# Retention decode read of the sample states regrouped into wide matmuls with a pick matrix, and the GLA chunk-state matmuls reordered

A Trainium2 kernel in raw Bass, reviewed for correctness before it was run.

## The reference

~~~python
import jax, jax.numpy as jnp
from jax import lax
import numpy as np
D_MODEL = 1024
BATCH = 1
SEQ = 512
DEPTH = 1
DEC_BATCH = 8
DEC_SEQ = 4
PAST_LEN = 4096
PAGE_SIZE = 128
RET_HEADS = 4
RET_DK = 128
RET_DV = 128
GLA_HEADS = 4
GLA_DK = 64
GLA_DV = 128
GLA_GATE_RANK = 16
GLA_GATE_TAU = 16.0
D_FF = 2816
CONV_WIDTH = 3
CHUNK = 64
ROPE_BASE = 10000.0
EPS = 1e-6
SPLIT_SIZES = (RET_HEADS * RET_DK, RET_HEADS * RET_DK, RET_HEADS * RET_DV, RET_HEADS * RET_DV,
               GLA_HEADS * GLA_DK, GLA_HEADS * GLA_DK, GLA_HEADS * GLA_DV, GLA_HEADS * GLA_DV,
               GLA_GATE_RANK, D_MODEL, D_MODEL)
D_IN = (2 * RET_HEADS * RET_DK + 2 * RET_HEADS * RET_DV + 2 * GLA_HEADS * GLA_DK
        + 2 * GLA_HEADS * GLA_DV + GLA_GATE_RANK + 2 * D_MODEL)
kernel_name = 'hybrid_retention_gla_convffn_step'
def rmsnorm(x, g):
    xf = x.astype(jnp.float32)
    y = xf * lax.rsqrt(jnp.mean(xf * xf, axis=-1, keepdims=True) + EPS)
    return (y * g.astype(jnp.float32)).astype(x.dtype)
def group_rmsnorm(o, g):
    B, L, H, dv = o.shape
    of = o.astype(jnp.float32)
    y = of * lax.rsqrt(jnp.mean(of * of, axis=-1, keepdims=True) + EPS)
    y = y.reshape(B, L, H * dv) * g.astype(jnp.float32)
    return y.astype(o.dtype)
def rotary(t, pos):
    half = t.shape[-1] // 2
    inv = ROPE_BASE ** (-jnp.arange(half, dtype=jnp.float32) / half)
    ang = pos[:, None] * inv[None, :]
    cos = jnp.cos(ang)[None, :, None, :]
    sin = jnp.sin(ang)[None, :, None, :]
    tf = t.astype(jnp.float32)
    t1, t2 = tf[..., :half], tf[..., half:]
    out = jnp.concatenate([t1 * cos - t2 * sin, t1 * sin + t2 * cos], axis=-1)
    return out.astype(t.dtype)
def chunked_gated_linear(q, k, v, log_a, s0):
    B, L, H, dk = q.shape
    dv = v.shape[-1]
    C = CHUNK if L % CHUNK == 0 else L
    n = L // C
    def to_chunks(t):
        return t.astype(jnp.float32).reshape(B, n, C, H, t.shape[-1]).transpose(1, 0, 3, 2, 4)
    qc, kc, vc, ac = to_chunks(q), to_chunks(k), to_chunks(v), to_chunks(log_a)
    mask = jnp.tril(jnp.ones((C, C), dtype=bool))
    def step(S, inp):
        qi, ki, vi, ai = inp
        b = jnp.cumsum(ai, axis=2)
        b_last = b[:, :, -1:, :]
        q_dec = qi * jnp.exp(b)
        k_dec = ki * jnp.exp(-b)
        scores = jnp.einsum('bhid,bhjd->bhij', q_dec, k_dec)
        scores = jnp.where(mask, scores, 0.0)
        o = (jnp.einsum('bhij,bhjv->bhiv', scores, vi)
             + jnp.einsum('bhid,bhdv->bhiv', q_dec, S))
        k_tail = ki * jnp.exp(b_last - b)
        S_new = (jnp.exp(b_last[:, :, 0, :])[..., None] * S
                 + jnp.einsum('bhjd,bhjv->bhdv', k_tail, vi))
        return S_new, o
    S, o = lax.scan(step, s0.astype(jnp.float32), (qc, kc, vc, ac))
    o = o.transpose(1, 0, 3, 2, 4).reshape(B, L, H, dv)
    return o.astype(v.dtype), S.astype(s0.dtype)
def causal_dwconv(u, prev, w, b):
    L = u.shape[1]
    ext = jnp.concatenate([prev.astype(u.dtype), u], axis=1)
    out = b + ext[:, 0:L] * w[0]
    for i in range(1, CONV_WIDTH):
        out = out + ext[:, i:i + L] * w[i]
    return out, ext[:, -(CONV_WIDTH - 1):]
def split_cols(p):
    outs, start = [], 0
    for s in SPLIT_SIZES:
        outs.append(p[..., start:start + s])
        start += s
    return outs
def layer(x, pos, s_ret, s_gla, conv_prev, ln1, w_in, w_gate_up, b_gate_up, g_ret, g_gla,
          w_ret_out, w_gla_out, w_o, ln2, w_up, conv_w, conv_b, w_down):
    B, L, _ = x.shape
    n = rmsnorm(x, ln1)
    proj = n @ w_in
    rq, rk, rv, rg, gq, gk, gv, gg, ga, m_r, m_g = split_cols(proj)
    rq = rotary(rq.reshape(B, L, RET_HEADS, RET_DK), pos)
    rk = rotary(rk.reshape(B, L, RET_HEADS, RET_DK), pos) * (RET_DK ** -0.5)
    rv = rv.reshape(B, L, RET_HEADS, RET_DV)
    log_gamma = jnp.log(1.0 - 2.0 ** (-5.0 - jnp.arange(RET_HEADS, dtype=jnp.float32)))
    log_g = jnp.broadcast_to(log_gamma[None, None, :, None], (B, L, RET_HEADS, RET_DK))
    o_r, s_ret_new = chunked_gated_linear(rq, rk, rv, log_g, s_ret)
    y_r = (group_rmsnorm(o_r, g_ret) * jax.nn.silu(rg)) @ w_ret_out
    z = (ga @ w_gate_up + b_gate_up).astype(jnp.float32)
    log_a = (jax.nn.log_sigmoid(z) / GLA_GATE_TAU).reshape(B, L, GLA_HEADS, GLA_DK)
    gq = gq.reshape(B, L, GLA_HEADS, GLA_DK) * (GLA_DK ** -0.5)
    gk = gk.reshape(B, L, GLA_HEADS, GLA_DK)
    gv = gv.reshape(B, L, GLA_HEADS, GLA_DV)
    o_g, s_gla_new = chunked_gated_linear(gq, gk, gv, log_a, s_gla)
    y_g = (group_rmsnorm(o_g, g_gla) * jax.nn.silu(gg)) @ w_gla_out
    mix = jax.nn.sigmoid(m_r) * y_r + jax.nn.sigmoid(m_g) * y_g
    h = x + mix @ w_o
    n2 = rmsnorm(h, ln2)
    up = n2 @ w_up
    u, vv = up[..., :D_FF], up[..., D_FF:]
    uc, conv_tail = causal_dwconv(u, conv_prev, conv_w, conv_b)
    h = h + (jax.nn.gelu(uc, approximate=False) * vv) @ w_down
    return h, s_ret_new, s_gla_new, conv_tail
def setup_inputs(seed: int = 0) -> dict:
    key = jax.random.key(seed)
    ks = jax.random.split(key, 24)
    f32 = jnp.float32
    def nrm(k, shape, scale):
        return jax.random.normal(k, shape, f32) * scale
    def gain(k, shape):
        return 1.0 + 0.02 * jax.random.normal(k, shape, f32)
    return {
        'x_prompt': nrm(ks[0], (BATCH, SEQ, D_MODEL), 1.0),
        'x_sample': nrm(ks[1], (DEC_BATCH, DEC_SEQ, D_MODEL), 1.0),
        'state_ret': nrm(ks[2], (DEPTH, DEC_BATCH, RET_HEADS, RET_DK, RET_DV), 0.3),
        'state_gla': nrm(ks[3], (DEPTH, DEC_BATCH, GLA_HEADS, GLA_DK, GLA_DV), 0.3),
        'cache_conv': nrm(ks[4], (DEPTH, DEC_BATCH, CONV_WIDTH - 1, D_FF), 1.0),
        'ln1': gain(ks[5], (DEPTH, D_MODEL)),
        'w_in': nrm(ks[6], (DEPTH, D_MODEL, D_IN), D_MODEL ** -0.5),
        'w_gate_up': nrm(ks[7], (DEPTH, GLA_GATE_RANK, GLA_HEADS * GLA_DK), GLA_GATE_RANK ** -0.5),
        'b_gate_up': nrm(ks[8], (DEPTH, GLA_HEADS * GLA_DK), 0.1),
        'g_ret': gain(ks[9], (DEPTH, RET_HEADS * RET_DV)),
        'g_gla': gain(ks[10], (DEPTH, GLA_HEADS * GLA_DV)),
        'w_ret_out': nrm(ks[11], (DEPTH, RET_HEADS * RET_DV, D_MODEL), (RET_HEADS * RET_DV) ** -0.5),
        'w_gla_out': nrm(ks[12], (DEPTH, GLA_HEADS * GLA_DV, D_MODEL), (GLA_HEADS * GLA_DV) ** -0.5),
        'w_o': nrm(ks[13], (DEPTH, D_MODEL, D_MODEL), D_MODEL ** -0.5),
        'ln2': gain(ks[14], (DEPTH, D_MODEL)),
        'w_up': nrm(ks[15], (DEPTH, D_MODEL, 2 * D_FF), D_MODEL ** -0.5),
        'conv_w': nrm(ks[16], (DEPTH, CONV_WIDTH, D_FF), CONV_WIDTH ** -0.5),
        'conv_b': nrm(ks[17], (DEPTH, D_FF), 0.02),
        'w_down': nrm(ks[18], (DEPTH, D_FF, D_MODEL), D_FF ** -0.5),
        'ln_f': gain(ks[19], (D_MODEL,)),
    }
def reference(x_prompt, x_sample, state_ret, state_gla, cache_conv, ln1, w_in, w_gate_up,
              b_gate_up, g_ret, g_gla, w_ret_out, w_gla_out, w_o, ln2, w_up, conv_w, conv_b,
              w_down, ln_f):
    Bp, Lp, _ = x_prompt.shape
    Ls = x_sample.shape[1]
    dt = x_prompt.dtype
    pos_p = jnp.arange(Lp, dtype=jnp.float32)
    pos_s = PAST_LEN + jnp.arange(Ls, dtype=jnp.float32)
    hp, hs = x_prompt, x_sample
    rp, rs, gp, gs, cp, cs = [], [], [], [], [], []
    for l in range(DEPTH):
        wl = (ln1[l], w_in[l], w_gate_up[l], b_gate_up[l], g_ret[l], g_gla[l], w_ret_out[l],
              w_gla_out[l], w_o[l], ln2[l], w_up[l], conv_w[l], conv_b[l], w_down[l])
        zr = jnp.zeros((Bp, RET_HEADS, RET_DK, RET_DV), dt)
        zg = jnp.zeros((Bp, GLA_HEADS, GLA_DK, GLA_DV), dt)
        zc = jnp.zeros((Bp, CONV_WIDTH - 1, D_FF), dt)
        hp, sr_p, sg_p, cv_p = layer(hp, pos_p, zr, zg, zc, *wl)
        hs, sr_s, sg_s, cv_s = layer(hs, pos_s, state_ret[l], state_gla[l], cache_conv[l], *wl)
        rp.append(sr_p); rs.append(sr_s)
        gp.append(sg_p); gs.append(sg_s)
        cp.append(cv_p); cs.append(cv_s)
    y_prompt = rmsnorm(hp, ln_f)
    y_sample = rmsnorm(hs, ln_f)
    return (y_prompt, y_sample, jnp.stack(rp), jnp.stack(rs), jnp.stack(gp), jnp.stack(gs),
            jnp.stack(cp), jnp.stack(cs))
_drawn_inputs = setup_inputs
def setup_inputs(seed=0):
    import zlib
    import numpy as np
    out = dict(_drawn_inputs(seed))
    spreads = {}
    factors = {'g_ret': 8.0, 'g_gla': 8.0, 'ln2': 2.74, 'conv_b': 5.473, 'ln_f': 2.84}
    for name, (base, spread) in spreads.items():
        noise = np.random.default_rng([zlib.crc32(name.encode()), seed]).standard_normal(out[name].shape)
        drawn = base * np.exp(spread * noise) if base else spread * noise
        out[name] = __import__('jax').numpy.asarray(drawn.astype(out[name].dtype))
    for name, factor in factors.items():
        out[name] = (out[name] * factor).astype(out[name].dtype)
    return out
~~~

## The kernel before

This version passed the check below.

Parts that the change does not touch are left out, as marked.

~~~python
from contextlib import ExitStack
import numpy as np
import concourse.bass as bass
from concourse import mybir
F32 = mybir.dt.float32
F32R = mybir.dt.float32r
U32 = mybir.dt.uint32
ALU = mybir.AluOpType
ACT = mybir.ActivationFunctionType
P = 128
D_MODEL, SEQ, DEC_BATCH, DEC_SEQ, PAST_LEN = 1024, 512, 8, 4, 4096
HEADS, RET_DK, DV, GLA_DK, RANK = 4, 128, 128, 64, 16
D_FF, CONV_WIDTH, CHUNK, EPS = 2816, 3, 64, 1e-6
NS = DEC_BATCH * DEC_SEQ
NT = SEQ + NS
HALF = NT // 2
NJ = SEQ // P
NC = SEQ // CHUNK
KD = D_MODEL // P
KF = D_FF // P
UC = 256
EXT = 2 + SEQ + DEC_BATCH * (DEC_SEQ + 2)
CONV = EXT - 2
RQ, RK, RV, RG, GQ, GK, GV, GG, GA, MR = 0, 512, 1024, 1536, 2048, 2304, 2560, 3072, 3584, 3600
MG = MR + D_MODEL
HEAD_UNITS = [("gq", GQ), ("gk", GK), ("ga", GA), ("gv", GV), ("gv", GV + UC), ("rq", RQ), ("rq", RQ + UC),
              ("rk", RK), ("rk", RK + UC), ("rv", RV), ("rv", RV + UC), ("gg", GG), ("gg", GG + UC),
              ("rg", RG), ("rg", RG + UC)]
U_GA = 2
U_GATE = len(HEAD_UNITS)
GATES = [("gate", 0, 0), ("gate", 1, 0), ("out", None, 0)]
for _q in range(1, 4):
    GATES += [("four", 0, _q), ("three", 0, _q), ("four", 1, _q), ("three", 1, _q), ("out", None, _q)]
U_BLOCK = U_GATE + 3
U_WO = U_GATE + len(GATES)
U_UP = U_WO + 4
UPS = []
for _i in range(KF // 2):
    UPS += [("u", _i)] + ([("four", _i), ("three", _i)] if 1 <= _i <= 8 else [("v", _i)])
U_DOWN = U_UP + len(UPS)
UP_BLOCKS = range(1, 9)
KH = KF // 2
MD = 4
RING = 5
PARTS = 7 * MD
V_LN1, V_LN2, V_LNF, V_GRET, V_GGLA, V_CW, V_CB = 0, 8, 16, 24, 28, 32, 32 + 3 * KF
NV = V_CB + KF
C1_ID, C1_ONE, C1_EPS, C1_N = 0, 128, 256, 264
C2_DS, C2_QD, C2_TL, C2_TLS, C2_BM, C2_U, C2_U4, C2_N = 0, 128, 256, 260, 264, 272, 400, 432
def constants():
    f = np.float32
    c1 = np.zeros((P, C1_N), f)
    c1[:, C1_ID:C1_ID + P] = np.eye(P)
    c1[:, C1_ONE:C1_ONE + P] = 1.0
    c1[:, C1_EPS] = EPS
    c2 = np.zeros((P, C2_N), np.float64)
    gamma = 1.0 - 2.0 ** (-5.0 - np.arange(HEADS))
    scale = RET_DK ** -0.5
    s = np.arange(NS)
    same = (s[:, None] // DEC_SEQ == s[None, :] // DEC_SEQ) & (s[:, None] <= s[None, :])
    j = np.arange(P)
    chunk = (j[:, None] // CHUNK == j[None, :] // CHUNK) & (j[:, None] <= j[None, :])
    decay = np.zeros((P, HEADS, 2, P))
    for h in range(HEADS):
        c2[:NS, C2_DS + NS * h:C2_DS + NS * (h + 1)] = same * gamma[h] ** (s[None, :] - s[:, None]) * scale
        c2[:, C2_QD + NS * h:C2_QD + NS * (h + 1)] = gamma[h] ** (s % DEC_SEQ + 1)
        c2[:, C2_TL + h] = gamma[h] ** (P - 1 - j) * scale
        c2[:NS, C2_TLS + h] = gamma[h] ** (DEC_SEQ - 1 - s % DEC_SEQ) * scale
        gap = j[None, :] - j[:, None]
        decay[:, h, 0] = np.where(gap >= 0, gamma[h] ** np.maximum(gap, 0) * scale, 0.0)
        decay[:, h, 1] = gamma[h] ** (j + 1)[None, :]
    c2[:3 * NS, C2_BM:C2_BM + DEC_BATCH] = np.tile(s[:, None] // DEC_SEQ == np.arange(DEC_BATCH)[None, :], (3, 1))
    c2[:, C2_U:C2_U + P] = chunk / 16.0
    c2[:NS, C2_U4:C2_U4 + NS] = same / 16.0
    half = RET_DK // 2
    inv = (10000.0 ** (-(np.arange(half, dtype=f) / f(half)).astype(np.float64))).astype(f)
    pos = np.concatenate([np.arange(SEQ), PAST_LEN + s % DEC_SEQ]).astype(f)
    ang = (inv[:, None] * pos[None, :]).astype(f).astype(np.float64)
    rope = np.stack([np.concatenate([np.cos(ang), np.cos(ang)]), np.concatenate([-np.sin(ang), np.sin(ang)])], 1)
    return c1, c2.astype(f), decay.astype(f), rope.astype(f)
def gamma(h, n):
    return float((1.0 - 2.0 ** (-5.0 - h)) ** n)
class Steps:
    def __init__(self, eng, sem):
        self.eng, self.sem, self.n, self.off = eng, sem, 0, 0
    def did(self, ins):
        ins.then_inc(self.sem, 1)
        self.n += 1
    def wait(self):
        self.eng.wait_ge(self.sem, self.off + self.n)
# ... lines 91 to 96 left out
PSUM_STEPS = ("rstd1", "vec", "cache", "v", "z", "zs", "b", "kt", "gs", "gt", "gu", "gx", "go", "gw", "gn", "rk", "rs", "ro", "rw", "rp", "rn")
def middle_order():
    after = {
# ... lines 100 to 109 left out
        (12, 0): [("gn", 3), ("rsq", 0)],
        (12, 1): [("ro", 1), ("sl", 0), ("sl", 1), ("sl", 2), ("y1", 0), ("y1", 1)],
        (13, 0): [("rs", 2), ("rp", 2), ("ri", 0), ("y1", 2)],
        (13, 1): [("ro", 2), ("sl", 3), ("sl", 4), ("sl", 5), ("y1", 3), ("y2", 1)],
        (14, 0): [("y2", 2), ("y2", 3), ("y1", 4)],
        (14, 1): [("rn", 3), ("sl", 6), ("sl", 7), ("ri", 3), ("y2", 5), ("y1", 6), ("y1", 7), ("y2", 6), ("y2", 7)],
    }
    within = {
        (3, 0): {6: [("za",)]}, (3, 1): {2: [("zs",), ("la",)]},
        (7, 0): {2: [("gx", 0)], 5: [("gy", 0), ("gw", 0)]}, (7, 1): {3: [("gw", 1)]},
        (9, 1): {2: [("gx", 1)], 5: [("gy", 1), ("gw", 2)]},
        (10, 1): {4: [("gw", 3), ("rk", 0), ("gi", 0)]}, (11, 0): {4: [("rs", 0), ("rp", 0), ("gi", 1)]},
        (11, 1): {2: [("v", 7)], 4: [("ro", 0)]}, (12, 0): {4: [("gn", 2), ("rk", 1), ("gsq", 3), ("gi", 2)]},
        (12, 1): {4: [("rs", 1), ("rp", 1), ("gi", 3)]},
# ... lines 124 to 146 left out
def build(nc, A, O):
    USE = aux_uses()
    ORDER = middle_order()
    ctx = ExitStack()
    base = (nc.sbuf_base + 31) // 32 * 32
    T = NT * 4
    def at(name, shape, off, dt=F32):
        return nc.alloc_sbuf_tensor_at(name, shape, dt, offset=base + off)
    UB = KD * UC * 4
# ... lines 156 to 164 left out
    AB = KH * P * 4
# ... lines 166 to 180 left out
    R = o + T
# ... lines 182 to 185 left out
    VB = (NJ + 1) * HEADS * DV * 4
# ... lines 187 to 191 left out
    C = vr_o + VB
# ... lines 193 to 203 left out
    s0g = at("s0g", [P, DEC_BATCH, DV], g); g += 4096
    ktn = at("ktn", [P, NJ, P], g); g += 2048
    kts = at("kts", [NS, P], g); g += 512
    gvm = at("gvm", [3 * NS, DEC_BATCH, DV], g, F32R); g += 4096
    bcum, ebp, ebm, etl = (at(n, [P, NT], g + i * T) for i, n in enumerate(("bcum", "ebp", "ebm", "etl")))
    g += 4 * T
# ... lines 210 to 213 left out
    o += 2 * T
    s0r = [at(f"s0r{i}", [P, DEC_BATCH, DV], o + i * 4096) for i in range(2)]
    ga = at("ga", [2 * RANK + 1, NT], o)
    wg = at("wg", [2 * RANK + 1, 256], o + T)
# ... lines 218 to 227 left out
    rsc = at("rsc", [P, NJ, P], o)
    rsp = at("rsp", [P, NJ - 1, DV], o + NJ * P * 4)
    mx = [at(f"mx{i}", [P, NT], o + i * T) for i in range(2)]
    o += 5120
# ... lines 232 to 235 left out
    grs2 = [grs, at("grs1", [P, NT], C + 11 * T)]
    o += 2 * T
    c2 = at("c2", [P, C2_N], o)
    o = (o + C2_N * 4 + 31) // 32 * 32
    pt = at("pt", [P, KF, 18], o)
    qbs = at("qbs", [P, 2, NS], o + (KF * 18 * 4 + 31) // 32 * 32 + P * 4)
    k3 = at("k3", [3 * NS, P], o + (KF * 18 * 4 + 31) // 32 * 32, F32R)
    gv3 = at("gv3", [3 * NS, DV], o_sc + 2 * T, F32R)
    END = o + (KF * 18 * 4 + 31) // 32 * 32 + P * 4 + 2 * NS * 4
    assert base + END <= nc.sbuf_usable_end, (base + END, nc.sbuf_usable_end)
    rkn = at("rkn", [P, NJ, P], vg_o)
    rks = at("rks", [NS, P], vg_o + 2048)
    rvm = at("rvm", [3 * NS, DEC_BATCH, DV], vg_o + 2560, F32R)
    rv3 = at("rv3", [3 * NS, DV], vg_o + 7424, F32R)
    assert 7424 + DV * 4 <= VB
    rqs = at("rqs", [P, NS], vg_o + 6656)
    rss = at("rss", [NS, NS], vg_o + 6784)
    rst = at("rst", [P, DV], vg_o + 6912)
    rqd = at("rqd", [P, NJ - 1, P], vg_o + 7936)
    assert 7936 + (NJ - 1) * P * 4 <= VB
    mhi = at("mhi", [P, KD, NT], R, F32R)
    mlo = at("mlo", [P, KD, NT], R + KD * T, F32R)
    gsig = at("gsig", [P, 4, NT], vr_o)
    assert R + 2 * KD * T <= vr_o
    tsum, tlow = ([[(at(n + "0", [P, 4, HALF], C + 16 * T, dt), 4)], [(at(n + "1", [P, 4, HALF], C + 18 * T, dt), 4)],
                   [(at(n + "2", [P, 4, HALF], o_rope, dt), 4)],
                   [(at(n + "3", [P, 3, HALF], C + 20 * T, dt), 3), (at(n + "3b", [P, 1, HALF], vr_o + 4 * T, dt), 1)]]
                  for n, dt in (("tsum", F32), ("tlow", F32R)))
    assert C + 20 * T + 3 * HALF * 4 <= o_sc and vr_o + 4 * T + HALF * 4 <= C
    thigh = [[(at("thigh0", [P, 4, HALF], R + 6 * T, F32R), 4)], [(at("thigh1", [P, 4, HALF], R + 14 * T, F32R), 4)],
             [(nhi[:, 0:4, HALF:NT], 4)], [(nlo[:, 0:4, HALF:NT], 4)]]
# ... lines 267 to 269 left out
    g_sums = nc.dram_tensor("g_sums", [P, 2, 3, 4, 4 * P], F32).ap()
    gact = at("gact", [P, KF, NT], R)
    BB = KH * HALF * 4
    bhi = [at(f"bhi{s}", [P, KH, HALF], R + KF * T + 2 * s * BB, F32R) for s in range(2)]
    blo = [at(f"blo{s}", [P, KH, HALF], R + KF * T + (2 * s + 1) * BB, F32R) for s in range(2)]
    TB = R + KF * T + 2 * BB
    HB = HALF * 4
# ... lines 277 to 283 left out
    v_sums = nc.dram_tensor("v_sums", [P, len(UP_BLOCKS), 4, 4 * P], F32).ap()
    first.append(at("first2", [P, KH, P], R + KF * T + 3 * BB))
    w_sums = nc.dram_tensor("w_sums", [4, P, KH, MD * P], F32).ap()
# ... lines 287 to 289 left out
    cb = at("cb", [P, EXT], f + 2272)
    seqs = ext[:, 2 + SEQ:EXT].rearrange("p (b t) -> p b t", t=DEC_SEQ + 2)
    conv_seqs = cb[:, 2 + SEQ:EXT].rearrange("p (b t) -> p b t", t=DEC_SEQ + 2)[:, :, 0:DEC_SEQ]
    gl = [at(f"gl{i}", [P, NT], f + 4544 + i * T) for i in range(2)]
    assert f + 4544 + 2 * T <= o
# ... lines 295 to 304 left out
    mm = ctx.enter_context(nc.psum_tensor("mm", [P, 4, 512], F32))
    ax = ctx.enter_context(nc.psum_tensor("ax", [P, 4, 512], F32))
# ... lines 307 to 315 left out
    def sem(name):
        return ctx.enter_context(nc.semaphore(name))
# ... lines 318 to 345 left out
    finb_ready = sem("finb_ready")
    ones_row, masks_clear = sem("ones_row"), sem("masks_clear")
    z_abs, ln_done, la_ready = sem("z_abs"), sem("ln_done"), sem("la_ready")
    b_gap, decays, qkd_ready = sem("b_gap"), sem("decays"), sem("qkd_ready")
    s0g_in, s0g_out, gst_out = map(sem, ("s0g_in", "s0g_out", "gst_out"))
    gvm_ready, rvm_ready = sem("gvm_ready"), sem("rvm_ready")
    qbs_ready = sem("qbs_ready")
    k3_high, k3_ready = sem("k3_high"), sem("k3_ready")
    osq_done, o_ready = sem("osq_done"), sem("o_ready")
    swapped, qk_ready = sem("swapped"), sem("qk_ready")
    dec_in = [sem(f"dec_in{i}") for i in range(2)]
    s0r_in = [sem(f"s0r_in{i}") for i in range(2)]
    s0r_out = [sem(f"s0r_out{i}") for i in range(2)]
    rst_out = sem("rst_out")
    rqd_ready = sem("rqd_ready")
    silu_done, y_prod, y_hi, y_lo = map(sem, ("silu_done", "y_prod", "y_hi", "y_lo"))
    vs_begun = [sem(f"vs_begun{i}") for i in range(4)]
    vs_done = [sem(f"vs_done{i}") for i in range(4)]
    gs_begun = [sem(f"gs_begun{i}") for i in range(4)]
    gs_done = [sem(f"gs_done{i}") for i in range(4)]
    ghi_part, glo_part = sem("ghi_part"), sem("glo_part")
    t_first, t_made, t_hi, t_lo = map(sem, ("t_first", "t_made", "t_hi", "t_lo"))
    block_done, block_kept, block_added, block_scaled = map(sem, ("block_done", "block_kept", "block_added", "block_scaled"))
    gate_done, m_sum, m_hi, m_lo = map(sem, ("gate_done", "m_sum", "m_hi", "m_lo"))
    ext_prev, ext_saved = sem("ext_prev"), sem("ext_saved")
    cb_first, conv_done, gelu_done, gl_scaled = map(sem, ("cb_first", "conv_done", "gelu_done", "gl_scaled"))
    fin_ready, conv_out, y_done, y_done_a, y_out, y_out_a = map(
        sem, ("fin_ready", "conv_out", "y_done", "y_done_a", "y_out", "y_out_a"))
    block = ctx.enter_context(nc.Block())
    HALVES = (slice(0, HALF), slice(HALF, NT))
    PAIR = (slice(0, GLA_DK), slice(GLA_DK, P))
    LOWER, UPPER = slice(0, KH), slice(KH, KF)
    PIECES = (slice(0, 4), slice(4, 8), slice(8, KH))
    B_OF = ((LOWER, HALVES[1]), (LOWER, HALVES[1]), (LOWER, HALVES[0]), (LOWER, HALVES[1]),
            (UPPER, HALVES[1]), (UPPER, HALVES[0]), (UPPER, HALVES[1]))
    T_UP = KH + KH // 2 + 1
    def sums_for(p, i):
        return {1: T_UP, 2: T_UP, 3: T_UP + i + 1, 6: T_UP + 3 + i + 1}.get(p)
    SQUARES = ((16, 4, 0), (17, 5, 0), (18, 6, 0), (19, 7, 0), (20, 0, 1), (21, 1, 1), (21, 0, 0), (22, 2, 1), (22, 1, 0),
               (23, 3, 1), (23, 2, 0), (24, 3, 0), (25, 4, 1), (25, 5, 1), (26, 6, 1))
    def b_piece(p, i):
        ks, t = B_OF[p]
        return slice(ks.start + PIECES[i].start, ks.start + PIECES[i].stop), t
    def piece_at(u):
        if u < 3:
# ... lines 391 to 394 left out
    A_OF = ((0, 0), S_1, S_3, S_2, (1, 0), S_4, (1, 1))
    W_DOWN = A["w_down"][0].rearrange("(k p) n -> p k n", p=P)
    def w_block(kh, mh, m):
        return W_DOWN[:, KH * kh:KH * (kh + 1), P * (MD * mh + m):P * (MD * mh + m + 1)]
    SUM_ROWS = (slice(0, 3), slice(3, 6), slice(6, 9), slice(9, KH))
# ... lines 400 to 414 left out
    FW = [n + 10 for n in F0]
    FU = [n + 4 for n in FW]
    FD = [n + KF - len(UP_BLOCKS) for n in FU]
    BLOCK_BANKS = (0, 1, 0, 3, 1, 2, 3)
# ... lines 419 to 423 left out
    PIECED = [u for u in range(U_BLOCK, U_DOWN) if u < U_WO or gate_kind(u) in ("four", "three")
# ... lines 425 to 459 left out
    W_UP = A["w_up"][0].rearrange("(k p) n -> p k n", p=P)
# ... lines 461 to 465 left out
    W_IN = A["w_in"][0].rearrange("(k p) n -> p k n", p=P)
# ... lines 467 to 470 left out
        return g_sums[:, g, :, i].rearrange("p q (k c) -> p q k c", c=P)
    def aux_wait_filled(eng, name):
        k = USE[name]
        eng.wait_ge(aux_filled[k % 2], k // 2 + 1)
    def aux_wait_drained(eng, name):
        k = USE[name]
        eng.wait_ge(aux_drained[k % 2], k // 2 + 1)
    def aux_take(eng, name):
        k = USE[name]
        if k >= 2:
            eng.wait_ge(aux_drained[k % 2], k // 2)
    def filled_sem(name):
        return aux_filled[USE[name] % 2]
    def drained_sem(name):
        return aux_drained[USE[name] % 2]
    def gla_out(h):
        return gqk[:, h // 2 + 2 * (1 - h % 2), :]
    NORMS = [s for s in ORDER if s[0] in ("gn", "rn")]
    LAST_AUX = [n for n in USE if USE["rstd2"] - 2 <= USE[n] < USE["rstd2"]]
    def normed(s):
        return gla_out(s[1]) if s[0] == "gn" else qk[:, s[1], :]
    def y_parts(n):
        h = n % HEADS
        return ysil[n], (HEADS + h if n < HEADS else h), \
            ("gn", h) if n < HEADS else ("rn", h)
    def vdst(h):
        big, small = (vg, vgs) if h < HEADS else (vr, vrs)
        c = (h % HEADS) * DV
        return big[:, :, c:c + DV], small[:, c:c + DV]
    @block.sync
    def _(sp):
# ... lines 502 to 505 left out
        for c in range(NJ):
            f = slice(2 * P * c, 2 * P * (c + 1))
            sp.dma_start(x_nat[:, :, f], xp[:, :, f]).then_inc(x_in[c], 16)
            sp.dma_start(raw[0][:, 2 * c:2 * c + 2, :], w_in[:, 2 * c:2 * c + 2, HEAD_UNITS[0][1]:HEAD_UNITS[0][1] + UC]
# ... lines 510 to 625 left out
    def _(pool):
# ... lines 627 to 660 left out
        pool.dma_start(cache[:, :], A["cache_conv"][0].rearrange("b r d -> (b r) d")).then_inc(cache_in, 16)
        pool.dma_start(c2[:, :], A["c2"]).then_inc(c2_in, 16)
        pool.dma_start(cosT[:, :], A["rope"][:, 0, :]).then_inc(rope_in, 16)
        pool.dma_start(sinT[:, :], A["rope"][:, 1, :]).then_inc(rope_in, 16)
# ... lines 665 to 675 left out
        for s in ORDER:
# ... lines 677 to 726 left out
            elif s[0] == "rk" and s[1] > 0:
                aux_wait_filled(pool, ("ro", s[1] - 1))
                decayed_queries(s[1])
                key_low(s, rks, 2 + s[1] + 1, (rvm_ready, s[1] + 1))
            elif s == ("rk", 0):
                pool.wait_ge(qk_ready, 8)
                for h in range(2):
                    pool.dma_start(s0r[h][:, :, :], A["state_ret"][0, :, h].rearrange("b c v -> c b v")
                                   ).then_inc(s0r_in[h], 16)
                aux_wait_filled(pool, ("gw", 3))
                decayed_queries(0)
                key_low(s, rks, 3, (gvm_ready, HEADS))
# ... lines 739 to 741 left out
            elif s[0] == "rw":
# ... lines 743 to 751 left out
                if h + 2 < HEADS:
                    pool.wait_ge(s0r_out[h % 2], 16)
                    pool.dma_start(s0r[h % 2][:, :, :], A["state_ret"][0, :, h + 2].rearrange("b c v -> c b v")
                                   ).then_inc(s0r_in[h % 2], 16)
            elif s[0] == "rp":
                aux_wait_drained(pool, s)
# ... lines 758 to 777 left out
        def up_pair(i):
            for j in range(2):
# ... lines 780 to 786 left out
                pool.tensor_copy(pt[:, t:t + 1, 2:18].rearrange("p o (b t) -> p o b t", t=2),
                                 seqs[:, :, DEC_SEQ:DEC_SEQ + 2].unsqueeze(1)).then_inc(ext_saved, 1)
            for j in range(2):
                pool.wait_ge(gelu_done, i * 2 + j + 1)
# ... lines 791 to 818 left out
    def _(act):
        st = Steps(act, act_step)
        def run(out, in_, func, done, **kw):
            return act.activation(out, in_, func, **kw).then_inc(done, 1)
        def hi(u, s, landed_count, slot_free=None):
            act.wait_ge(landed[s], landed_count - (32 if s == 0 else 0))
# ... lines 825 to 846 left out
        for s in ORDER:
# ... lines 848 to 901 left out
            elif k == "ex":
# ... lines 903 to 906 left out
                if p == 1:
                    aux_wait_drained(act, ("gw", 1))
                    aux_wait_filled(act, ("gt", 0))
                aux_wait_drained(act, ("b", p))
# ... lines 911 to 914 left out
            elif k == "kt":
                p = s[1]
                aux_wait_filled(act, s)
                if p == 1:
                    aux_wait_filled(act, ("gw", 1))
                st.did(act.activation(ktn[:, :, :], bank(s, 0).rearrange("p (j c) -> p j c", j=NJ), ACT.Copy))
                st.did(act.activation(k3[0:NS, :], bank(s, 1)[0:NS, 0:P], ACT.Copy))
                run(k3[NS:2 * NS, :], bank(s, 1)[0:NS, 0:P], ACT.Copy, k3_high)
# ... lines 923 to 934 left out
            elif k in ("gsq", "rsq"):
                aux_wait_drained(act, ("go", s[1] // 2) if k == "gsq" else ("ro", s[1]))
                if k == "gsq":
                    aux_wait_drained(act, ("gx", s[1] // 2))
# ... lines 939 to 943 left out
                run(gsq[:, :], normed(NORMS[n]), ACT.Square, osq_done)
            elif k in ("gn", "rn"):
                aux_wait_filled(act, s)
                if norms > 1:
                    act.wait_ge(o_ready, norms - 1)
                run(halves(grs2[norms % 2][:, :]), bank2(s), ACT.Sqrt, drained_sem(s), scale=1.0 / DV, bias=eps)
                norms += 1
            elif k == "rope":
                i = s[1]
                act.wait_ge(drained[i % 2], fills(i % 2, 5 + i // 2))
                if i > 0:
                    act.wait_ge(qk_ready, i)
                half = RET_DK // 2
                st.did(act.activation(swp[0:half, :], qk[half:P, i, :], ACT.Copy))
                run(swp[half:P, :], qk[0:half, i, :], ACT.Copy, swapped)
            elif k == "rx":
                s = ("ro", s[1])
                aux_wait_filled(act, s)
                st.did(act.activation(qk[:, s[1], 0:SEQ], bank(s, 0), ACT.Copy))
                run(qk[:, s[1], SEQ:NT], bank(s, 1)[:, 0:NS], ACT.Copy, drained_sem(s))
            elif k == "sl":
                n = s[1]
                u, j = 11 + n // 2, n % 2
                act.wait_ge(drained[j], fills(j, u))
                run(y_parts(n)[0][:, :], y_parts(n)[0][:, :], ACT.Silu, silu_done)
            elif k == "y2":
                n = s[1]
                if n == 0:
                    act.wait_ge(gst_out, 32)
                    act.wait_ge(s0g_out, 32)
                act.wait_ge(y_prod, n + 1)
# ... lines 975 to 1196 left out
    def _(dve):
# ... lines 1198 to 1206 left out
        def scaled(out, j, count):
            dve.wait_ge(filled[j], count)
            dve.tensor_tensor(halves(out), slot(j), halves(rstd[:, :]), ALU.mult).then_inc(drained[j], 1)
        def inverse(out, name, done):
            aux_wait_drained(dve, name)
            dve.reciprocal(out, out).then_inc(done, 1)
        adds = [0]
        def add_square(out, places, first):
# ... lines 1215 to 1232 left out
        for s in ORDER:
# ... lines 1234 to 1276 left out
            elif k == "mt" and s[1] >= 2:
# ... lines 1278 to 1289 left out
                elif kind in ("gg", "rg"):
                    y = 2 * (u - 11) + j
                    if y == 0:
                        aux_wait_filled(dve, ("gw", 3))
                        dve.wait_ge(gst_out, 32)
                    if y >= HEADS:
# ... lines 1296 to 1401 left out
            elif k == "rk":
                h = s[1]
                aux_wait_filled(dve, s)
                aux_wait_filled(dve, ("rp", h - 1) if h else ("gw", 3))
                st.did(dve.tensor_scalar(rkn[:, :, :], bank(s, 0).rearrange("p (j c) -> p j c", j=NJ),
                                         c2[:, C2_TL + h:C2_TL + h + 1], None, ALU.mult))
# ... lines 1408 to 1411 left out
            elif k == "rs":
# ... lines 1413 to 1415 left out
                aux_wait_filled(dve, s)
                aux_wait_filled(dve, ("ro", h - 1) if h else ("go", 1))
                st.did(dve.tensor_tensor(rsc[:, :, :], bank(s, 0).rearrange("p (j i) -> p j i", j=NJ),
                                         dec[h // 2][:, h % 2, 0:1, :].to_broadcast([P, NJ, P]), ALU.mult))
                dve.tensor_tensor(rss[:, :], bank(s, 1)[0:NS, 0:NS], c2[0:NS, C2_DS + NS * h:C2_DS + NS * (h + 1)],
                                  ALU.mult).then_inc(drained_sem(s), 1)
            elif k == "rp":
                h = s[1]
                aux_wait_filled(dve, s)
                aux_wait_filled(dve, ("ro", h - 1) if h else ("gx", 1))
                st.did(dve.tensor_copy(rsp[:, 0, :], bank(s, 0)[:, 0:DV]))
                for j in range(1, NJ):
# ... lines 1428 to 1745 left out
    def _(pe):
# ... lines 1747 to 1758 left out
        def gate_product():
# ... lines 1760 to 1765 left out
            return ins
        def small(out, w, x, start=True, stop=True, done=None):
            ins = pe.matmul(out, w, x, start=start, stop=stop, skip_group_check=True)
            if done is not None:
                ins.then_inc(done, 1)
        def turn(out, in_, done=None):
            ins = pe.transpose(out, in_, ident[0:in_.shape[0], 0:in_.shape[0]])
            if done is not None:
                ins.then_inc(done, 1)
        def turn_tokens(name, src):
            aux_take(pe, name)
# ... lines 1777 to 1784 left out
        def keep_busy(n):
            for _ in range(n):
                small(mm[:, 3, 0:P], zeros[:, :], zeros[:, :])
        pe.wait_ge(zeros_ready, 1)
        keep_busy(8)
        pe.wait_ge(c1_in, 16)
        pe.wait_ge(ln1_in, 16)
        aux_take(pe, "ln1")
        turn(bank("ln1", 0)[:, 0:KD], lnrow[:, :], filled_sem("ln1"))
        name = ("x", NJ)
        pe.wait_ge(x_in[NJ], 16)
        aux_take(pe, name)
        for f in range(KD):
            turn(bank(name, 0)[:, NS * f:NS * (f + 1)], x_smp[:, P * f:P * (f + 1)], filled_sem(name) if f == KD - 1 else None)
        keep_busy(2)
        def turn_x(c):
# ... lines 1801 to 1805 left out
            for i in range(2):
                f = 2 * c + i
                for j in range(NJ):
                    turn(bank(name, i)[:, P * j:P * (j + 1)], x_nat[:, j, P * f:P * (f + 1)],
                         filled_sem(name) if i and j == NJ - 1 else None)
        def first_unit(c):
            pe.wait_ge(*((lo0_part, c + 1) if c < NJ - 1 else (lo_ready, 1)))
# ... lines 1813 to 1815 left out
                        pe.wait_ge(*((n_lo, k + 1) if x is nlo else (n_hi, k + 1)))
                        for j in js:
                            for a in range(2):
                                ins = pe.matmul(mm[:, 2 * j + a, 0:HALF], w[:, k, P * j:P * (j + 1)],
                                                x[:, k, HALF * a:HALF * (a + 1)],
                                                start=k == 0 and m == 0, stop=k == KD - 1 and m == 2)
                            if k == KD - 1 and m == 2:
                                ins.then_inc(filled[j], 1)
        for c in range(NJ):
            turn_x(c)
            if c < 2:
                keep_busy(4 - c)
            if c > 0:
                first_unit(c - 1)
        first_unit(NJ - 1)
        def sample_states(h, sequences):
            for b in sequences:
                t = slice(DEC_SEQ * b, DEC_SEQ * (b + 1))
                small(bank(("ro", h), 1)[:, t], s0r[h % 2][:, b, :], rqs[:, t], start=False, stop=b == DEC_BATCH - 1)
        k_done = 0
        for s in ORDER:
            k = s[0]
            if k in ("mt", "mh"):
                u, j = s[1:3]
                kind, n = HEAD_UNITS[u][0], fills(j, u)
                if u == 0:
                    continue
                if k_done == 0:
                    pe.wait_ge(lo_ready, u + 1)
                    if n >= 2:
                        pe.wait_ge(drained[j], n - 1)
                if k == "mh":
                    product(j, u % 2, j, every[k_done:s[3]], nhi, nlo, first=k_done == 0, last=False)
                    k_done = s[3]
                    continue
# ... lines 1851 to 1853 left out
            elif k == "vec":
                pe.wait_ge(vec_in, 112)
                aux_take(pe, "vec")
                turn(bank("vec", 0)[:, 0:NV], vrow[:, :], filled_sem("vec"))
            elif k == "cache":
                pe.wait_ge(cache_in, 16)
                aux_take(pe, "cache")
                for t in range(KF):
                    turn(bank("cache", 0)[:, 16 * t:16 * (t + 1)], cache[:, P * t:P * (t + 1)],
                         filled_sem("cache") if t == KF - 1 else None)
            elif k == "rstd1":
                pe.wait_ge(acc1_done, 1)
# ... lines 1866 to 1871 left out
            elif k in ("za", "z"):
# ... lines 1873 to 1877 left out
                for j in range(2) if k == "za" else range(2, NJ):
                    small(bank(s, j // 2)[:, 256 * (j % 2):256 * (j % 2 + 1)], ga[:, P * j:P * (j + 1)],
                          wg[:, :], done=filled_sem(s) if j == NJ - 1 else None)
            elif k == "zs":
                aux_take(pe, s)
                small(bank(s, 0)[0:NS, 0:256], ga[:, SEQ:NT], wg[:, :], done=filled_sem(s))
            elif k == "b":
                p = s[1]
# ... lines 1886 to 1888 left out
                for j in range(NJ):
                    small(bank(s, 0)[:, P * j:P * (j + 1)], la[:, j, P * p:P * (p + 1)], c2[:, C2_U:C2_U + P])
                small(bank(s, 1)[:, 0:NS], las[:, P * p:P * (p + 1)], c2[0:NS, C2_U4:C2_U4 + NS], done=filled_sem(s))
            elif k == "kt":
                pe.wait_ge(qkd_ready, s[1] + 1)
                turn_tokens(s, etl)
            elif k == "gs":
# ... lines 1896 to 1898 left out
                for j in range(NJ):
                    c = slice(P * j, P * (j + 1))
                    for i, r in enumerate(PAIR):
                        small(bank(s, i)[:, c], ebm[r, c], gqk[r, p, c], done=filled_sem(s) if i and j == NJ - 1 else None)
            elif k == "gt":
                p = s[1]
                pe.wait_ge(qkd_ready, p + 1)
                aux_take(pe, s)
                for i, r in enumerate(PAIR):
                    small(bank(s, i)[0:NS, 0:NS], ebm[r, SEQ:NT], gqk[r, p, SEQ:NT], done=filled_sem(s) if i else None)
            elif k == "gu":
                p = s[1]
                aux_wait_drained(pe, ("kt", p))
                aux_wait_drained(pe, ("v", 2 * p))
                aux_wait_drained(pe, ("v", 2 * p + 1))
                aux_take(pe, s)
                for h in (2 * p, 2 * p + 1):
                    o = slice(GLA_DK * (h % 2), GLA_DK * (h % 2) + GLA_DK)
                    for c in range(NC):
                        t = slice(CHUNK * (c % 2), CHUNK * (c % 2) + CHUNK)
                        small(bank(s, c % 2)[o, DV * (c // 2):DV * (c // 2 + 1)], ktn[t, c // 2, o],
                              vg[t, c // 2, DV * h:DV * (h + 1)],
                              done=filled_sem(s) if h % 2 and c == NC - 1 else None)
            elif k == "go":
                p = s[1]
                aux_wait_drained(pe, ("gs", p))
                aux_wait_drained(pe, ("gu", p))
                aux_take(pe, s)
                for i in range(2):
                    h = 2 * p + i
                    for j in range(NJ):
                        small(bank(s, i)[:, P * j:P * (j + 1)], vg[:, j, DV * h:DV * (h + 1)], gsc[i][:, j, :], start=j == 0,
                              stop=False)
                for c in range(1, NC):
                    t = slice(CHUNK * c, CHUNK * (c + 1))
                    for i, r in enumerate(PAIR):
                        small(bank(s, i)[:, t], gst[r, p, c - 1, :], gqk[r, p, t], start=False, stop=True,
                              done=filled_sem(s) if i and c == NC - 1 else None)
            elif k in ("gx", "gy"):
                p = s[1]
                s = ("gx", p)
                if k == "gx":
# ... lines 1941 to 1944 left out
                    for i in range(2):
                        h = 2 * p + i
                        small(bank(s, 0)[:, NS * i:NS * (i + 1)], vgs[:, DV * h:DV * (h + 1)], gss[i][:, :], start=i == 0,
                              stop=False)
                out = bank(s, 0)[:, 0:2 * NS].rearrange("p (h t) -> p h t", h=2)
                for b in range(4) if k == "gx" else range(4, DEC_BATCH):
                    t = slice(DEC_SEQ * b, DEC_SEQ * (b + 1))
                    small(out[:, :, t], s0g[:, b, :], qbs[:, :, t], start=False, stop=b == DEC_BATCH - 1,
                          done=filled_sem(s) if b == DEC_BATCH - 1 else None)
            elif k in ("gw", "rw"):
                h = s[1]
                if k == "gw":
                    pe.wait_ge(gvm_ready, h + 1)
                    pe.wait_ge(k3_ready, h // 2 + 1)
# ... lines 1959 to 1964 left out
                for a in range(2):
                    small(bank(s, a), k3[:, :], vm[:, 4 * a:4 * (a + 1), :].rearrange("s b v -> s (b v)"),
                          done=filled_sem(s) if a else None)
            elif k in ("gn", "rn"):
                pe.wait_ge(osq_done, NORMS.index(s) + 1)
# ... lines 1970 to 1973 left out
            elif k == "rs":
                h = s[1]
                aux_take(pe, s)
                for j in range(NJ):
                    c = slice(P * j, P * (j + 1))
                    small(bank(s, 0)[:, c], qk[:, HEADS + h, c], qk[:, h, c])
                small(bank(s, 1)[0:NS, 0:NS], qk[:, HEADS + h, SEQ:NT], qk[:, h, SEQ:NT], done=filled_sem(s))
            elif k == "rp":
                h = s[1]
                aux_wait_drained(pe, ("rk", h))
                aux_wait_drained(pe, ("v", HEADS + h))
                aux_take(pe, s)
                for j in range(NJ):
                    small(bank(s, 0)[:, DV * j:DV * (j + 1)], rkn[:, j, :], vr[:, j, DV * h:DV * (h + 1)],
                          done=filled_sem(s) if j == NJ - 1 else None)
            elif k == "ro":
                h = s[1]
                aux_wait_drained(pe, ("rs", h))
                aux_take(pe, s)
                for j in range(NJ):
                    small(bank(s, 0)[:, P * j:P * (j + 1)], vr[:, j, DV * h:DV * (h + 1)], rsc[:, j, :], start=j == 0,
                          stop=j == 0)
                pe.wait_ge(s0r_in[h % 2], 16 * (h // 2 + 1))
                small(bank(s, 1)[:, 0:NS], vrs[:, DV * h:DV * (h + 1)], rss[:, :], stop=False)
                sample_states(h, range(4))
            elif k == "rx":
                h = s[1]
                s = ("ro", h)
                sample_states(h, range(4, DEC_BATCH))
                aux_wait_drained(pe, ("rp", h))
                pe.wait_ge(rqd_ready, h + 1)
                for j in range(1, NJ):
                    small(bank(s, 0)[:, P * j:P * (j + 1)], rsp[:, j - 1, :], rqd[:, j - 1, :], start=False,
                          done=filled_sem(s) if j == NJ - 1 else None)
        def block_product(u, b, bank_of, product, first, step, xh, xl):
            s = u % 2
            start = product not in (2, 4, 6)
            last = b - 2 if b < 6 else b - 1
            if start and last >= 0:
                pe.wait_ge(block_kept, 3 * last + 3)
                if product:
                    pe.wait_ge(block_added, 4 * last + {1: 2, 3: 4, 5: 3}[product])
            if product == 2:
                pe.wait_ge(block_kept, 3 * b + 1)
            elif product == 4:
                pe.wait_ge(block_kept, 3 * b + 2)
            elif product == 6:
                pe.wait_ge(block_added, 4 * b + 1)
            out = bank_of[:, BLOCK_BANKS[product], 0:HALF]
            for k in range(4):
                c = slice(first + step * k, first + step * k + P)
                wh, wl = flat(whi[s])[:, c], flat(wlo[s])[:, c]
                for m, (w, x) in enumerate(((wh, xh(k)), (wh, xl(k)), (wl, xh(k)))):
# ... lines 2027 to 2194 left out
INPUTS = ["x_prompt", "x_sample", "state_ret", "state_gla", "cache_conv", "ln1", "w_in", "w_gate_up", "b_gate_up",
          "g_ret", "g_gla", "w_ret_out", "w_gla_out", "w_o", "ln2", "w_up", "conv_w", "conv_b", "w_down", "ln_f"]
OUTPUTS = [(1, SEQ, D_MODEL), (DEC_BATCH, DEC_SEQ, D_MODEL), (1, 1, HEADS, RET_DK, DV), (1, DEC_BATCH, HEADS, RET_DK, DV),
           (1, 1, HEADS, GLA_DK, DV), (1, DEC_BATCH, HEADS, GLA_DK, DV), (1, 1, CONV_WIDTH - 1, D_FF),
           (1, DEC_BATCH, CONV_WIDTH - 1, D_FF)]
def kernel(**inputs):
# ... lines 2201 to 2204 left out
    for name, a in [(n, inputs[n]) for n in INPUTS] + list(zip(("c1", "c2", "decay", "rope"), constants())):
        a = np.ascontiguousarray(a)
        arrays[f"in_{name}"] = a
        aps[name] = nc.dram_tensor(f"in_{name}", a.shape, mybir.dt.from_np(a.dtype), kind="ExternalInput").ap()
    outs = [nc.dram_tensor(f"out_{i}", shape, F32, kind="ExternalOutput").ap() for i, shape in enumerate(OUTPUTS)]
# ... lines 2210 to 2213 left out
~~~

## The change

For each retention head, the eight narrow matmuls that each load one sample state as weights become four. The decayed sample queries are now the stationary operand, and two states stream past at a time into a 32-partition strip. ScalarE copies the [128, 2, 128] result to SBUF, and two small matmuls with a 0/1 pick matrix add each token's own row, transposed, onto the intra-sequence term. The GLA `gu` matmuls are reordered so that neighbouring instructions use different row groups and banks, and the column group changes at every second instruction.

~~~diff
--- before.py
+++ after.py
@@ -45,9 +45,9 @@
 PARTS = 7 * MD
 V_LN1, V_LN2, V_LNF, V_GRET, V_GGLA, V_CW, V_CB = 0, 8, 16, 24, 28, 32, 32 + 3 * KF
 NV = V_CB + KF
 C1_ID, C1_ONE, C1_EPS, C1_N = 0, 128, 256, 264
-C2_DS, C2_QD, C2_TL, C2_TLS, C2_BM, C2_U, C2_U4, C2_N = 0, 128, 256, 260, 264, 272, 400, 432
+C2_DS, C2_QD, C2_TL, C2_TLS, C2_BM, C2_U, C2_U4, C2_PICK, C2_N = 0, 128, 256, 260, 264, 272, 400, 432, 464
 def constants():
     f = np.float32
     c1 = np.zeros((P, C1_N), f)
     c1[:, C1_ID:C1_ID + P] = np.eye(P)
@@ -71,8 +71,9 @@
         decay[:, h, 1] = gamma[h] ** (j + 1)[None, :]
     c2[:3 * NS, C2_BM:C2_BM + DEC_BATCH] = np.tile(s[:, None] // DEC_SEQ == np.arange(DEC_BATCH)[None, :], (3, 1))
     c2[:, C2_U:C2_U + P] = chunk / 16.0
     c2[:NS, C2_U4:C2_U4 + NS] = same / 16.0
+    c2[NS * (s // DEC_SEQ // 2) + s, C2_PICK + s] = 1.0
     half = RET_DK // 2
     inv = (10000.0 ** (-(np.arange(half, dtype=f) / f(half)).astype(np.float64))).astype(f)
     pos = np.concatenate([np.arange(SEQ), PAST_LEN + s % DEC_SEQ]).astype(f)
     ang = (inv[:, None] * pos[None, :]).astype(f).astype(np.float64)
@@ -247,8 +248,9 @@
     rks = at("rks", [NS, P], vg_o + 2048)
     rvm = at("rvm", [3 * NS, DEC_BATCH, DV], vg_o + 2560, F32R)
     rv3 = at("rv3", [3 * NS, DV], vg_o + 7424, F32R)
     assert 7424 + DV * 4 <= VB
+    rso = at("rso", [P, 2, DV], C + 10 * T)
     rqs = at("rqs", [P, NS], vg_o + 6656)
     rss = at("rss", [NS, NS], vg_o + 6784)
     rst = at("rst", [P, DV], vg_o + 6912)
     rqd = at("rqd", [P, NJ - 1, P], vg_o + 7936)
@@ -357,8 +359,9 @@
     s0r_in = [sem(f"s0r_in{i}") for i in range(2)]
     s0r_out = [sem(f"s0r_out{i}") for i in range(2)]
     rst_out = sem("rst_out")
     rqd_ready = sem("rqd_ready")
+    states_done, states_kept = sem("states_done"), sem("states_kept")
     silu_done, y_prod, y_hi, y_lo = map(sem, ("silu_done", "y_prod", "y_hi", "y_lo"))
     vs_begun = [sem(f"vs_begun{i}") for i in range(4)]
     vs_done = [sem(f"vs_done{i}") for i in range(4)]
     gs_begun = [sem(f"gs_begun{i}") for i in range(4)]
@@ -482,8 +485,10 @@
     def filled_sem(name):
         return aux_filled[USE[name] % 2]
     def drained_sem(name):
         return aux_drained[USE[name] % 2]
+    def states_out(h):
+        return bank(("ro", h), 1)[:, 2 * DV:4 * DV].rearrange("p (e v) -> p e v", e=2)
     def gla_out(h):
         return gqk[:, h // 2 + 2 * (1 - h % 2), :]
     NORMS = [s for s in ORDER if s[0] in ("gn", "rn")]
     LAST_AUX = [n for n in USE if USE["rstd2"] - 2 <= USE[n] < USE["rstd2"]]
@@ -955,8 +960,16 @@
                     act.wait_ge(qk_ready, i)
                 half = RET_DK // 2
                 st.did(act.activation(swp[0:half, :], qk[half:P, i, :], ACT.Copy))
                 run(swp[half:P, :], qk[0:half, i, :], ACT.Copy, swapped)
+            elif k == "ro":
+                h = s[1]
+                if h == 0:
+                    aux_wait_filled(act, ("gw", 3))
+                else:
+                    aux_wait_filled(act, ("ro", h - 1))
+                act.wait_ge(states_done, h + 1)
+                run(rso[:, :, :], states_out(h), ACT.Copy, states_kept)
             elif k == "rx":
                 s = ("ro", s[1])
                 aux_wait_filled(act, s)
                 st.did(act.activation(qk[:, s[1], 0:SEQ], bank(s, 0), ACT.Copy))
@@ -1827,12 +1840,21 @@
                 keep_busy(4 - c)
             if c > 0:
                 first_unit(c - 1)
         first_unit(NJ - 1)
-        def sample_states(h, sequences):
-            for b in sequences:
-                t = slice(DEC_SEQ * b, DEC_SEQ * (b + 1))
-                small(bank(("ro", h), 1)[:, t], s0r[h % 2][:, b, :], rqs[:, t], start=False, stop=b == DEC_BATCH - 1)
+        def sample_states(h):
+            pe.wait_ge(s0r_in[h % 2], 16 * (h // 2 + 1))
+            for g in range(4):
+                r = slice(NS * g, NS * (g + 1))
+                small(states_out(h)[r, :, :].rearrange("p e v -> p (e v)"), rqs[:, :],
+                      s0r[h % 2][:, 2 * g:2 * g + 2, :].rearrange("c b v -> c (b v)"), done=states_done if g == 3 else None)
+        def pick_states(h):
+            pe.wait_ge(states_kept, h + 1)
+            out, pick = (t.rearrange("p (g e t) -> p e g t", e=2, t=DEC_SEQ)
+                         for t in (bank(("ro", h), 1)[:, 0:NS], c2[:, C2_PICK:C2_PICK + NS]))
+            for e in range(2):
+                small(out[:, e], rso[:, e, :], pick[:, e], start=False,
+                      stop=e == 1, done=filled_sem(("ro", h)) if e else None)
         k_done = 0
         for s in ORDER:
             k = s[0]
             if k in ("mt", "mh"):
@@ -1911,15 +1933,15 @@
                 aux_wait_drained(pe, ("kt", p))
                 aux_wait_drained(pe, ("v", 2 * p))
                 aux_wait_drained(pe, ("v", 2 * p + 1))
                 aux_take(pe, s)
-                for h in (2 * p, 2 * p + 1):
-                    o = slice(GLA_DK * (h % 2), GLA_DK * (h % 2) + GLA_DK)
-                    for c in range(NC):
-                        t = slice(CHUNK * (c % 2), CHUNK * (c % 2) + CHUNK)
-                        small(bank(s, c % 2)[o, DV * (c // 2):DV * (c // 2 + 1)], ktn[t, c // 2, o],
-                              vg[t, c // 2, DV * h:DV * (h + 1)],
-                              done=filled_sem(s) if h % 2 and c == NC - 1 else None)
+                for j in range(NJ):
+                    for h in (2 * p, 2 * p + 1):
+                        o = slice(GLA_DK * (h % 2), GLA_DK * (h % 2) + GLA_DK)
+                        for r in range(2):
+                            t = slice(CHUNK * r, CHUNK * (r + 1))
+                            small(bank(s, r)[o, DV * j:DV * (j + 1)], ktn[t, j, o], vg[t, j, DV * h:DV * (h + 1)],
+                                  done=filled_sem(s) if j == NJ - 1 and h % 2 and r else None)
             elif k == "go":
                 p = s[1]
                 aux_wait_drained(pe, ("gs", p))
                 aux_wait_drained(pe, ("gu", p))
@@ -1989,23 +2011,21 @@
             elif k == "ro":
                 h = s[1]
                 aux_wait_drained(pe, ("rs", h))
                 aux_take(pe, s)
+                sample_states(h)
                 for j in range(NJ):
                     small(bank(s, 0)[:, P * j:P * (j + 1)], vr[:, j, DV * h:DV * (h + 1)], rsc[:, j, :], start=j == 0,
                           stop=j == 0)
-                pe.wait_ge(s0r_in[h % 2], 16 * (h // 2 + 1))
                 small(bank(s, 1)[:, 0:NS], vrs[:, DV * h:DV * (h + 1)], rss[:, :], stop=False)
-                sample_states(h, range(4))
             elif k == "rx":
                 h = s[1]
                 s = ("ro", h)
-                sample_states(h, range(4, DEC_BATCH))
                 aux_wait_drained(pe, ("rp", h))
                 pe.wait_ge(rqd_ready, h + 1)
                 for j in range(1, NJ):
-                    small(bank(s, 0)[:, P * j:P * (j + 1)], rsp[:, j - 1, :], rqd[:, j - 1, :], start=False,
-                          done=filled_sem(s) if j == NJ - 1 else None)
+                    small(bank(s, 0)[:, P * j:P * (j + 1)], rsp[:, j - 1, :], rqd[:, j - 1, :], start=False)
+                pick_states(h)
         def block_product(u, b, bank_of, product, first, step, xh, xl):
             s = u % 2
             start = product not in (2, 4, 6)
             last = b - 2 if b < 6 else b - 1
~~~

## The check

The check is the build for the chip, then a run in the instruction-level simulator with its race detector on. The run must end, and the outputs must be finite and agree with the reference within bounds. The ways it can end:

A. it passes
B. a data race: two accesses to the same memory (SBUF, PSUM or DRAM) that nothing orders, a PSUM bank conflict among them
C. a semaphore race: a wait that different increments can meet, or an increment or clear that is not ordered with a wait and can change what the wait sees
D. deadlock or hang: instructions wait on each other for ever, whether the build finds the cycle, the simulator stops, or the run times out
E. NaN or inf turns up in an output or on the way
F. wrong values: finite, but they differ from the reference by more than the check allows
G. a read of memory that was never written or still holds another tile's data, or an access out of bounds
H. the build refuses the kernel: no space, an operand or instruction that the hardware rules do not allow, or a check of the builder such as low-precision accumulation
I. the chip stops the program with an error

## The review, before the run

**PSUM bank of `("ro", h)`, index 1 (most risk).** This bank now holds two things. Columns 256:512 hold `states_out(h)`, and columns 0:32 hold the output accumulator.

PE order in `ro` is as follows:
1. `sample_states(h)` writes columns 256:512, and its fourth matmul increments `states_done`.
2. Four matmuls write bank 0.
3. `small(bank(s, 1)[:, 0:NS], vrs[...], rss[:, :], stop=False)` writes bank 1 on all 128 partitions.

ACT waits `act.wait_ge(states_done, h + 1)` and then reads bank 1, columns 256:512, on all 128 partitions. PE's only wait on that read is `pe.wait_ge(states_kept, h + 1)` in `pick_states`, which runs in `rx`, after step 3. Nothing therefore orders the ACT read against the PE write of the same bank.

The bytes are disjoint. The Trainium skill, in "PSUM — Partial Sum Buffer", says that a TensorE write and a ScalarE read of one bank and quadrant collide even at disjoint columns, and that the guard must be per bank. The matmul in step 3 also has the default `start=True`, which clears the written-bits of the whole bank, including the columns ACT is reading.

The four bank-0 matmuls give ACT some time, but ACT is in order and may arrive late, and delay is not ordering. The visible aux uses elsewhere signal `filled_sem` only after PE's last write to both banks, so this is the first visible read beside an open use.

**Written-bits and values.** `sample_states` must precede the `vrs` matmul, because its starts would otherwise clear the accumulator's bits. The code has that order. The clear leaves the states' data in place. The `pick_states` matmuls use `start=False` on columns whose bits the `vrs` matmul set, so they add.

**Index map.** Strip g, row s holds q_s·S_b for b = 2g + e. The pick entry is at row `NS * (s // DEC_SEQ // 2) + s`, at most 127. With s = 8g + 4e + t, the view `"p (g e t) -> p e g t"` selects e on both sides. The pattern is 4×4 on `out` and on `pick`. Safe.

**Uninitialised reads.** Four strips × 32 partitions × 256 columns cover everything ACT copies. `rso` is fully written before PE reads it. Safe.

**Semaphores.** `states_done` and `states_kept` each get one increment per head from one engine, and the waits are h + 1. `filled_sem(("ro", h))` still gets one increment, moved to the e = 1 pick. Safe.

**Deadlock.** ACT at `ro` needs PE at the same ORDER step. PE at `rx` needs ACT at an earlier step. No cycle is visible.

**`rso` reuse.** Head h waits for `("ro", h - 1)` filled, which the last pick signals. The first write waits for `("gw", 3)`, the last of the GLA state matmuls on PE. The tile spans C + 10T to C + 10T + 1024, below `grs1` at C + 11T. The earlier and later owners of those bytes are in omitted lines, so some risk stays.

**`s0r`, `rqs`.** Both are read under the same waits as before, and the reads now finish earlier. Safe.

**`gu`.** The same sixteen matmuls run with c = 2j + r. Bank r still pairs with row group r. The increment falls on the last one (j = 3, odd h, r = 1). Safe.

**Build.** `c2` grows by 128 bytes per partition, guarded by the assert on `END`. The output start partitions 0/32/64/96 are legal column tiles. All operands are F32 and 256 columns fit a bank.

**Numerics.** Picking multiplies by 1.0 or 0.0 on finite values, so the result should match the old sums to rounding.

**Least trust:** the `vrs` matmul into bank 1 between `states_done` and `states_kept`. Waiting for `states_kept` before it, or placing the states in a bank of their own, would close it.

A 31%, B 56%, C 1%, D 3%, E 1%, F 2%, G 1%, H 4%, I 1%

Forecast: B.

## The result

The version failed with a data race.

~~~text
PsumBankConflict: PSUM bank conflict (core 0): Activation READ(ax) and the earlier PE WRITE(ax) both use PSUM bank 5, partitions 0-31, and nothing orders them: the earlier instruction is PE instruction #1363 and engine Activation is only synchronized with PE instructions through #1358. Two engines may not access one 2048-byte PSUM bank within the same 32-partition quadrant at the same time, reads included and whether or not their bytes overlap (here partitions 0-127 on PE and 0-127 on Activation): the bank is one single-ported RAM per partition and the hardware does not arbitrate. On trn2 the NEFF runs to completion and NRT reports TRAINIUM_NC_ERROR_TYPE_PSUM_COLLISION (NRT_EXEC_COMPLETED_WITH_ERR, code 1004), a colliding read can return corrupted data and a colliding Activation or DVE write is mostly dropped; measured for every pairing of a PE write, an Activation read or write and a DVE read or write in one block, clean across quadrants and across banks. Order the two with a semaphore wait, or put them on different banks. (neuron-cc's scheduler fences such pairs, in a pass concourse does not run; Tile serializes the accesses to each PSUM bank.)
Prior Instruction I-5438 :  PE Matmult out=[dt.float32@ax_set+512:[[2048, 128], [1, 32]]] in=[dt.float32@rss_135_set:[[32, 32], [1, 32]], dt.float32@vrs_76_set:[[512, 32], [1, 128]]] start_tensor_calc=True stop_tensor_calc=False tile_size=(32, 128) tile_position=(0, 0) 
Current Instruction I-1259 : ACT Activation wait:S[states_done]>=1 out=[dt.float32@rso_133_set:[[256, 128], [1, 256]]] in=[dt.float32@ax_set+768:[[2048, 128], [1, 256]], 0, 1, 0] func=ActivationFunctionType.Copy  update:S[states_kept]++1
~~~

## The repair

A later version passed the same check. Against the failing version:

~~~diff
--- before.py
+++ after.py
@@ -1843,18 +1843,19 @@
         first_unit(NJ - 1)
         def sample_states(h):
             pe.wait_ge(s0r_in[h % 2], 16 * (h // 2 + 1))
             for g in range(4):
                 r = slice(NS * g, NS * (g + 1))
                 small(states_out(h)[r, :, :].rearrange("p e v -> p (e v)"), rqs[:, :],
                       s0r[h % 2][:, 2 * g:2 * g + 2, :].rearrange("c b v -> c (b v)"), done=states_done if g == 3 else None)
         def pick_states(h):
             pe.wait_ge(states_kept, h + 1)
+            small(bank(("ro", h), 1)[:, 0:NS], vrs[:, DV * h:DV * (h + 1)], rss[:, :], stop=False)
             out, pick = (t.rearrange("p (g e t) -> p e g t", e=2, t=DEC_SEQ)
                          for t in (bank(("ro", h), 1)[:, 0:NS], c2[:, C2_PICK:C2_PICK + NS]))
             for e in range(2):
                 small(out[:, e], rso[:, e, :], pick[:, e], start=False,
                       stop=e == 1, done=filled_sem(("ro", h)) if e else None)
         k_done = 0
         for s in ORDER:
             k = s[0]
             if k in ("mt", "mh"):
@@ -2010,19 +2011,18 @@
                           done=filled_sem(s) if j == NJ - 1 else None)
             elif k == "ro":
                 h = s[1]
                 aux_wait_drained(pe, ("rs", h))
                 aux_take(pe, s)
                 sample_states(h)
                 for j in range(NJ):
                     small(bank(s, 0)[:, P * j:P * (j + 1)], vr[:, j, DV * h:DV * (h + 1)], rsc[:, j, :], start=j == 0,
                           stop=j == 0)
-                small(bank(s, 1)[:, 0:NS], vrs[:, DV * h:DV * (h + 1)], rss[:, :], stop=False)
             elif k == "rx":
                 h = s[1]
                 s = ("ro", h)
                 aux_wait_drained(pe, ("rp", h))
                 pe.wait_ge(rqd_ready, h + 1)
                 for j in range(1, NJ):
                     small(bank(s, 0)[:, P * j:P * (j + 1)], rsp[:, j - 1, :], rqd[:, j - 1, :], start=False)
                 pick_states(h)
         def block_product(u, b, bank_of, product, first, step, xh, xl):
~~~

## Which parts matter

Each of these was run through the same check:

- only the part of the repair at lines 1852 to 1852 (from `out, pick = (t.rearrange("p (g e t) -> p e g t", e=2, t=DEC_SEQ)`) of the failing version: failed with a data race, as before
- only the part of the repair at lines 2019 to 2019 (from `small(bank(s, 1)[:, 0:NS], vrs[:, DV * h:DV * (h + 1)], rss[:, :], sto`) of the failing version: gave wrong values ("output 0 (1, 512, 1024): relative error 6.417e-06 (under 2e-2 is asked for); farthest at (0, 305, 1001): 2.0254740715026855 for 2.0253548622131348 / output 1 (8, 4, 1024): relative error 3.487e-01 (under 2e-2 is asked for); farthest at (3, 2, 739): 6.5674920082092285 for 1.0614652633666992 / output 2 (1, 1, 4, 128, 128): relative error 4.459e-06 (under 2e-2 is asked for); farthest at (0, 0, 3, 11, 101): 1.3041212558746338 for 1.3041437864303589")

## Why

**The fault.** In the changed `ro` branch, PE issues three groups of matmuls:
1. `sample_states(h)` makes four matmuls into columns 256:512 of `bank(("ro", h), 1)`. The last one increments `states_done`.
2. Four matmuls go into bank index 0.
3. `small(bank(s, 1)[:, 0:NS], vrs[:, DV * h:DV * (h + 1)], rss[:, :], stop=False)` writes columns 0:32 of bank index 1.

ScalarE's new `ro` branch waits `act.wait_ge(states_done, h + 1)` and then copies columns 256:512 of bank index 1 into `rso`. PE first waits for that copy at `pe.wait_ge(states_kept, h + 1)` in `pick_states`, which is called from `rx`, after group 3. So the copy is ordered after group 1 only, and group 3 is ordered neither before nor after it.

**The message.** The wait is `S[states_done]>=1`, so this is h = 0. `ax` has 4 × 512 = 2048 elements per partition. PE's write at `ax_set+512` is therefore index 1, column 0, 32 columns wide. ScalarE's read at `ax_set+768` is index 1, column 256, 256 columns wide. The bytes are disjoint, but the 2 KiB bank is the same, and both accesses cover partitions 0-127.

The instruction numbers match the code. ScalarE is synchronized through PE #1358. Counting on from there, the four bank-0 matmuls are #1359 to #1362 and the `vrs` matmul is #1363, the one named. Its operands `rss` and `vrs` and `start_tensor_calc=True` agree.

**The repair.** It moves that one matmul from `ro` to `pick_states`, directly after the `states_kept` wait and before the two picks. ScalarE's copy has then finished before PE touches the bank again. The two bank-0 groups issued before that wait are on another bank and may still overlap the copy.

The values are kept. The `vrs` matmul starts the group with the default `start=True`, and the picks, with `start=False`, add to columns whose bits it has set. Its clear of the bank's bits now falls after the states have been copied. The move is a real ordering and does not merely silence the check.

**The runs of parts.**
- The added matmul alone leaves the old one in `ro`, and the run failed with the same race.
- The removal alone got past the race and gave wrong values: output 1 is off by 3.487e-01, while the printed figures for outputs 0 and 2 are about 6e-06 and 4e-06. The intra-sequence term is then never computed. The starts in `sample_states` have cleared the bits in all four quadrants, so the picks overwrite columns 0:32 with the state term only.

So the removal cures the race, the addition restores the sum, and both are needed.

**What has no part in it.** The repair leaves these alone, and the repaired version passes:
- the reordered `gu` loop;
- the pick matrix and the larger `c2`;
- the place and reuse of `rso`;
- the counts of `states_done` and `states_kept`;
- the 32-partition strips.

**Not settled.** The check stopped at the first head; the other three run the same code, but no message shows them. Nothing shown says whether the two accesses would meet in time. Putting the states in another bank, or waiting for `states_kept` before the matmul inside `ro`, should also order or separate the pair; neither was run.

## On a chip

It can do harm. The Trainium skill, in "PSUM — Partial Sum Buffer", states as measured on trn2 that a TensorE write and a ScalarE read of one bank and quadrant at the same time raise `PSUM_COLLISION` (status 1004) and mostly give the reader wrong data, even at disjoint columns; here that could corrupt `rso` and so the decode outputs. Whether the copy and the `vrs` matmul would really overlap in time on a chip is not shown.

## The review in hindsight

The review named the cause and the letter. The deciding step was to list PE's order in `ro`, find that the `states_kept` wait comes only in `rx`, and conclude "Nothing therefore orders the ACT read against the PE write of the same bank." Judging the pair by bank, not by the disjoint columns, was what mattered, and so was the remark that "delay is not ordering" for the four bank-0 matmuls in between. The first cure it proposed, waiting for `states_kept` before the `vrs` matmul, is the order that the repair sets up, although the repair moves the matmul to the wait.

One weakness is the 31% left on a pass. Both instructions, both waits and the shared bank were in the text shown, and the check includes a detector that asks for ordering, not for overlap in time. What remained open, such as the other owners of `rso`'s bytes, could add a fault but could not remove this one. The remark about `start=True` clearing bits beside the read adds nothing: the clear leaves the data that ScalarE reads, as the review itself says two paragraphs later.

## What to carry to other kernels

When a spare part of a PSUM bank is given to a second use, order every pair of engines by bank and quadrant; disjoint columns do not help. After a signal that lets another engine read the bank, look at every later write of the producer up to its wait for that reader: a write to the same bank and quadrant in between is unordered unless some other wait orders it. Moving such a write behind the wait orders that pair; check then that the accumulation group still begins with the matmul that clears its bits, and that the operands of the moved write are still held at its new place.
